# A change to a kernel

A Trainium2 kernel in raw Bass. Each change is traced through the code before it is run; then its result is given, and at the end why.

## The inputs

From the reference program:

~~~python
D_MODEL = 1024
BATCH = 1
SEQ = 512
DEPTH = 2
N_META = 16
D_FF = 2816
NORM_EPS = 1e-6
NEG_INF = -1e30
SWA_Q_HEADS = 8
SWA_KV_HEADS = 2
SWA_HEAD_DIM = 64
SWA_WINDOW = 128
SWA_BLOCK = 128
REL_BUCKETS = 32
REL_MAX_DIST = 128
SWA_Q_DIM = SWA_Q_HEADS * SWA_HEAD_DIM
SWA_KV_DIM = SWA_KV_HEADS * SWA_HEAD_DIM
DN_HEADS = 4
DN_HEAD_DIM = 128
DN_DIM = DN_HEADS * DN_HEAD_DIM
DN_CONV = 4
DN_CHUNK = 64
GLA_HEADS = 4
GLA_KEY_DIM = D_MODEL // 2
GLA_VAL_DIM = D_MODEL
GLA_GATE_RANK = 16
GLA_GATE_NORM = 16.0
GLA_CHUNK = 64
N_EVEN = (DEPTH + 1) // 2
N_ODD = DEPTH // 2
EVEN_IN_SIZES = (SWA_Q_DIM, SWA_KV_DIM, SWA_KV_DIM, DN_DIM, DN_DIM, DN_DIM, DN_DIM, DN_HEADS, DN_HEADS)
EVEN_IN_DIM = sum(EVEN_IN_SIZES)
EVEN_MIX_DIM = SWA_Q_DIM + DN_DIM
ODD_IN_SIZES = (GLA_KEY_DIM, GLA_KEY_DIM, GLA_VAL_DIM, GLA_VAL_DIM, GLA_GATE_RANK)
ODD_IN_DIM = sum(ODD_IN_SIZES)
kernel_name = "hybrid_swa_deltanet_gla_macaron"
_drawn_inputs = setup_inputs
def setup_inputs(seed: int = 0) -> dict:
    key = jax.random.key(seed)
    ks = jax.random.split(key, 24)
    f32 = jnp.float32
    def nrm(k, shape, fan_in):
        return jax.random.normal(k, shape, f32) * fan_in ** -0.5
    dt = jnp.exp(jax.random.uniform(ks[10], (N_EVEN, DN_HEADS), f32) * (math.log(0.1) - math.log(0.001))
                 + math.log(0.001))
    return {
        "x": jax.random.normal(ks[0], (BATCH, SEQ, D_MODEL), f32),
        "meta_tokens": jax.random.normal(ks[1], (N_META, D_MODEL), f32),
        "norm_w": 1.0 + 0.02 * jax.random.normal(ks[2], (DEPTH, 6, D_MODEL), f32),
        "ffn_w_gate": nrm(ks[3], (DEPTH, 2, D_MODEL, D_FF), D_MODEL),
        "ffn_w_up": nrm(ks[4], (DEPTH, 2, D_MODEL, D_FF), D_MODEL),
        "ffn_w_down": nrm(ks[5], (DEPTH, 2, D_FF, D_MODEL), D_FF),
        "rel_bias_table": 0.5 * jax.random.normal(ks[6], (REL_BUCKETS, SWA_Q_HEADS), f32),
        "even_w_in": nrm(ks[7], (N_EVEN, D_MODEL, EVEN_IN_DIM), D_MODEL),
        "even_conv_w": nrm(ks[8], (N_EVEN, DN_CONV, 3 * DN_DIM), DN_CONV),
        "swa_sinks": jax.random.normal(ks[9], (N_EVEN, SWA_Q_HEADS), f32),
        "dn_a_log": jnp.log(jax.random.uniform(ks[11], (N_EVEN, DN_HEADS), f32, 1.0, 16.0)),
        "dn_dt_bias": dt + jnp.log(-jnp.expm1(-dt)),
        "dn_norm_w": 1.0 + 0.02 * jax.random.normal(ks[12], (N_EVEN, DN_HEAD_DIM), f32),
        "even_w_out": nrm(ks[13], (N_EVEN, EVEN_MIX_DIM, D_MODEL), EVEN_MIX_DIM),
        "odd_w_in": nrm(ks[14], (N_ODD, D_MODEL, ODD_IN_DIM), D_MODEL),
        "gla_w_gate_up": nrm(ks[15], (N_ODD, GLA_GATE_RANK, GLA_KEY_DIM), GLA_GATE_RANK),
        "gla_b_gate": 0.1 * jax.random.normal(ks[16], (N_ODD, GLA_KEY_DIM), f32),
        "gla_norm_w": 1.0 + 0.02 * jax.random.normal(ks[17], (N_ODD, GLA_VAL_DIM // GLA_HEADS), f32),
        "odd_w_out": nrm(ks[18], (N_ODD, GLA_VAL_DIM, D_MODEL), GLA_VAL_DIM),
    }
def setup_inputs(seed=0):
    import zlib
    import numpy as np
    out = dict(_drawn_inputs(seed))
    spreads = {}
    factors = {'swa_sinks': 4.274, 'dn_norm_w': 3.105, 'gla_norm_w': 5.699}
    for name, (base, spread) in spreads.items():
        noise = np.random.default_rng([zlib.crc32(name.encode()), seed]).standard_normal(out[name].shape)
        drawn = base * np.exp(spread * noise) if base else spread * noise
        out[name] = __import__('jax').numpy.asarray(drawn.astype(out[name].dtype))
    for name, factor in factors.items():
        out[name] = (out[name] * factor).astype(out[name].dtype)
    return out
~~~

## The kernel

This version passes the check below. Parts that the changes do not touch are left out, as marked.

~~~python
from contextlib import ExitStack
import numpy as np
import concourse.bass as bass
from concourse import mybir
ACT = mybir.ActivationFunctionType
ALU = mybir.AluOpType
AX = mybir.AxisListType
F32 = mybir.dt.float32
F32R = mybir.dt.float32r
P = 128
META = 16
SEQ = 512
TOK = META + SEQ
D = 1024
DT = D // P
FF = 2816
FT = FF // P
FH = FT // 2
# ... lines 19 to 22 left out
QH, KVH, HD = 8, 2, 64
GRP = QH // KVH
NBLK = SEQ // P
DH = 4
CONV = 4
GH = 4
# ... lines 29 to 34 stand in the diff
RANK = 16
DN_DIM = 128
CONST_LOADS = 11
# ... lines 38 to 40 left out
TAIL = "tail"
# ... lines 42 to 70 left out
        cols = first + np.arange(len(rel))
# ... lines 72 to 85 left out
class Phase:
    def __init__(self, kind, layer, slots, cols, before, ffn=None):
        self.kind, self.layer, self.slots, self.cols, self.ffn = kind, layer, slots, cols, ffn
        self.slot0 = before["slots"]
        self.evac0 = before["evac"]
        self.f0 = before["f"]
        self.x0 = before["x"]
        self.a0 = before["a"]
        before["slots"] += slots
        if kind in ("gu", "in"):
            before["evac"] += slots
        if kind == "gu":
            before["a"] += slots // 2
# ... lines 99 to 112 stand in the diff
def plan(stop=None):
    n = {"slots": 0, "evac": 0, "f": 0, "x": 0, "a": 0}
    steps = []
    norms = 0
    sums = 0
# ... lines 118 to 124 stand in the diff
            n["x"] += DT
    norm(0, None, 0, False, FULL)
    for layer in range(2):
        cols = FULL
        for ffn in range(2):
            if ffn:
                cols = TAIL if layer else FULL
            steps.append(("dense", Phase("gu", layer, 2 * FT, cols, n, ffn=ffn)))
# ... lines 133 to 149 left out
def halves(cols):
    if cols == TAIL:
        return [(META, SEQ)]
    return [(0, HALF), (HALF, HALF)]
def token_cols(tile, cols):
    if cols == TAIL:
        return tile[:, META:TOK]
    return tile.rearrange("p (a b) -> p a b", a=2)
# ... lines 158 to 164 stand in the diff
            step.after = next((s for k, s in steps[at:] if k == "norm"), None)
    return steps
class Core:
    def __init__(self, nc, ctx, steps):
        self.nc, self.steps = nc, steps
        self.phases = [s for kind, s in steps if kind == "dense"]
        last = [s for kind, s in steps if kind == "norm"][-1]
        self.h_total = last.h0 + DT
        def sb(name, shape, dt=F32):
            return ctx.enter_context(nc.sbuf_tensor(name, shape, dt))
        def sem(name):
            return ctx.enter_context(nc.semaphore(name))
        self.h = sb("h", [P, DT, TOK])
        self.w_hl = sb("w_hl", [P, RING, 2, FH * P], F32R)
        self.stage = sb("stage", [P, 2, FH * P])
        self.rinv = sb("rinv", [P, TOK])
        self.sq_sum = sb("sq_sum", [P, TOK])
        self.t_gate = sb("t_gate", [P, TOK])
        self.t_up = sb("t_up", [P, TOK])
        self.ident = sb("ident", [P, P])
        self.ones = sb("ones", [P, P])
        self.norm_cols = sb("norm_cols", [P, 12 * DT])
# ... lines 187 to 192 stand in the diff
        self.acts = sb("acts", [P, 2, FT, TOK], F32R)
        self.psum = ctx.enter_context(nc.psum_tensor("psum", [P, 8, 512], F32))
        self.f_down = self.at("f_down", [P, DT, TOK], self.x_at)
        self.f_mix = self.at("f_mix", [P, DT, TOK], self.arena)
        at = self.arena
        def rows_at(name, rows, width):
            nonlocal at
            buf = self.at(name, [rows, width], at)
# ... lines 201 to 219 left out
        self.f_out = sem("f_out")
        self.sq_made = sem("sq_made")
        self.sq_added = sem("sq_added")
        self.sum_ready = sem("sum_ready")
# ... lines 224 to 229 stand in the diff
        self.consts_in = sem("consts_in")
        self.consts_set = sem("consts_set")
        self.cols_ready = sem("cols_ready")
# ... lines 233 to 236 left out
        self.out_flip = sem("out_flip")
        self.out_left = sem("out_left")
        self.out_right = sem("out_right")
# ... lines 240 to 245 stand in the diff
    def at(self, name, shape, offset, dt=F32):
        return self.nc.alloc_sbuf_tensor_at(name, shape, dt, offset=offset)
    def slot_kind(self, g):
        for p in self.phases:
            if p.slot0 <= g < p.slot0 + p.slots:
                if p.kind == "in" and g == p.slot0 + p.slots - 1:
                    return DT, RANK if p.layer else EVEN_GATES
                return (FH if p.kind == "down" else DT), P
        return None
class Slot:
    def __init__(self, phase, i, u, off=0):
        self.i, self.u, self.off = i, u, off
        self.base = phase.slot0 + u + off
        self.local = i * RING + (u + off)
        self.ring = self.base % RING
        self.stage = self.base % 2
        self.pair = self.ring
        self.peeled = isinstance(i, int)
        self.twice = phase.twice
# ... lines 265 to 270 left out
def walk(core, phase, engine, step, ahead=0):
# ... lines 272 to 286 left out
def split_hi(core, act, slot, kind):
    act.wait_ge(core.w_landed[slot.stage], slot.landed())
    if not slot.peeled or slot.count() > RING:
        act.wait_ge(core.slot_used, slot.count(RING))
    act.activation(weights(core.w_hl[:, slot.ring, 0, :], *kind), weights(core.stage[:, slot.stage, :], *kind),
                   ACT.Copy).then_inc(core.w_hi, 1)
def split_lo(core, dve, slot, kind):
# ... lines 294 to 296 left out
def split_ahead(core, engine, half, phase, i, u):
    slot = Slot(phase, i, u, AHEAD)
    g = phase.slot0 + (i * RING if isinstance(i, int) else RING) + u + AHEAD
    kind = core.slot_kind(g)
    if kind:
        half(core, engine, slot, kind)
# ... lines 303 to 305 left out
    for kind, phase in core.steps:
# ... lines 307 to 313 left out
def load_slot(core, sp, a, phase, i, u):
# ... lines 315 to 321 left out
    elif phase.kind == "down":
        w = a["ffn_w_down"][phase.layer, phase.ffn]
        half = u % 2
# ... lines 325 to 331 left out
    tiles = FH if phase.kind == "down" else DT
# ... lines 333 to 342 left out
    for part, moved in ((0, 0), (0, 1), (1, 0)):
        lhs = core.w_hl[:, slot.ring, part, w_tile * P:(w_tile + 1) * P]
        for b, (t0, n) in enumerate(halves(phase.cols)):
# ... lines 346 to 349 left out
def tensor_dense(core, pe, phase):
# ... lines 351 to 353 left out
    if phase.kind == "down":
        def step(i, u):
# ... lines 356 to 359 left out
            if u % 2 == 0:
                if isinstance(i, int) and i == 0:
                    pe.wait_ge(k.scaled, phase.evac0 - RING + 1 + u)
                else:
                    pe.wait_ge(k.f_out, m + (phase.f0 - 1))
            for kk in range(FH):
                kt = (u % 2) * FH + kk
                if isinstance(i, int) and i == 0 and u < 2:
                    pe.wait_ge(k.act_lo, phase.a0 - FT + kt + 1)
                op = products(k, pe, phase, slot, kt, kk, k.acts, kt == 0, kt == FT - 1)
            op.then_inc(k.slot_used, 1)
        walk(k, phase, pe, step)
# ... lines 372 to 377 stand in the diff
            slot.out_pair = slot.pair
        for kt in range(DT):
            pe.wait_ge(k.x_lo, phase.x0 - DT + kt + 1)
            for slot in group:
# ... lines 382 to 387 stand in the diff
    def step(i, u):
        if early and isinstance(i, int) and i == 0 and u < RING - 1:
            return
# ... lines 391 to 397 stand in the diff
                pe.wait_ge(k.scaled, i * RING + (u + phase.evac0 - RING + 1))
        for kt in range(DT):
            op = products(k, pe, phase, slot, kt, kt, k.x_hl, kt == 0, kt == DT - 1)
# ... lines 401 to 411 stand in the diff
    pe.wait_ge(k.consts_in, 16 * CONST_LOADS)
    pe.transpose(k.psum[:, 0, 0:12 * DT], k.rows_norm[0:12 * DT, :], k.ident[0:12 * DT, 0:12 * DT])
    pe.transpose(k.psum[:, 1, 0:VEC_ROWS], k.rows_vec[0:VEC_ROWS, :], k.ident[0:VEC_ROWS, 0:VEC_ROWS])
    pe.matmul(k.psum[0:QH, 2, 0:512], k.table[:], k.bucket_hot[:, 0:512], start=True, stop=True)
    pe.matmul(k.psum[0:QH, 3, 0:V_ALL - 512], k.table[:], k.bucket_hot[:, 512:V_ALL], start=True,
              stop=True).then_inc(k.cols_flip, 1)
    pe.wait_ge(k.tok_in, 32)
    for kt in range(DT):
        pair = (kt + 2) % RING
        if kt >= 2:
            pe.wait_ge(k.h_new, max(kt - RING + 1, 1))
            pe.wait_ge(k.cols_ready, 4)
        pe.transpose(k.psum[:, 2 * pair, 0:META], k.rows_meta[0:META, kt * P:(kt + 1) * P], k.ident[0:META, 0:META])
        for b in range(NBLK):
            at = META + b * P if b < 2 else (b - 2) * P
            op = pe.transpose(k.psum[:, 2 * pair + b // 2, at:at + P], k.rows_x[:, b, kt * P:(kt + 1) * P], k.ident[:])
        op.then_inc(k.tok_flip, 1)
    pe.wait_ge(k.h_new, DT)
    for kind, step in k.steps:
        if kind == "dense":
# ... lines 432 to 439 stand in the diff
            odd_tensor(k, pe, step)
    for b in range(NBLK):
# ... lines 442 to 444 left out
        for kt in range(DT):
# ... lines 446 to 452 left out
def bank_cols(core, pair, cols):
    if cols == TAIL:
        return core.psum[:, 2 * pair, 0:SEQ]
    return core.psum[:, 2 * pair:2 * pair + 2, 0:HALF]
def root(core, act, norm, n, half):
    k = core
    act.wait_ge(k.sum_ready, n + 1)
# ... lines 460 to 469 stand in the diff
        act.wait_ge(k.h_new, norm.h0 + kt + 1)
        tile = k.h[:, kt, norm.t0:TOK]
        col = norm.pre_col + kt
# ... lines 473 to 486 stand in the diff
            if u % 2 == 0:
                act.wait_ge(k.scaled, slot.local + (phase.evac0 + 1))
                act.activation(token_cols(k.t_gate[:, :], phase.cols), token_cols(k.t_gate[:, :], phase.cols),
                               ACT.Silu).then_inc(k.gate_silu, 1)
            else:
                act.wait_ge(k.act_full, t + (phase.a0 + 1))
                act.activation(token_cols(tile_at(k.acts[:, 0], t), phase.cols), token_cols(k.t_up[:, :], phase.cols),
                               ACT.Copy).then_inc(k.act_hi, 1)
        elif phase.kind == "down" and u % 2:
            pair = (phase.slot0 + u - 1) % RING
            result_tile(k, act, phase, slot, pair, i * 2 + u // 2, u // 2, k.f_down)
        elif phase.kind == "out":
            result_tile(k, act, phase, slot, slot.pair, slot.local, u % 2, k.f_mix)
    walk(k, phase, act, step, AHEAD)
def tile_at(buf, t):
    if isinstance(t, int):
        return buf[:, t, :]
    return buf[:, bass.ds(t, 1), :].rearrange("p a t -> p (a t)")
def result_tile(core, act, phase, slot, pair, m, odd, buf):
    k, norm = core, phase.after
# ... lines 507 to 513 stand in the diff
    scale = k.norm_cols[:, col:col + 1] if isinstance(m, int) else k.norm_cols[:, bass.ds(col, 1)]
    act.activation(token_cols(tile_at(buf, m), phase.cols), src, ACT.Copy, scale=scale).then_inc(k.f_out, 1)
def scalar_program(core, act):
    k = core
    act.wait_ge(k.cols_flip, 1)
    act.activation(k.norm_cols[:, :], k.psum[:, 0, 0:12 * DT], ACT.Copy).then_inc(k.cols_ready, 1)
    act.activation(k.vec_cols[:, 0:VEC_ROWS], k.psum[:, 1, 0:VEC_ROWS], ACT.Copy).then_inc(k.cols_ready, 1)
    act.activation(k.bias_row[0:QH, 0:512], k.psum[0:QH, 2, 0:512], ACT.Copy).then_inc(k.cols_ready, 1)
    act.activation(k.bias_row[0:QH, 512:V_ALL], k.psum[0:QH, 3, 0:V_ALL - 512], ACT.Copy).then_inc(k.cols_ready, 1)
# ... lines 523 to 526 left out
    for kind, step in k.steps:
# ... lines 528 to 535 left out
    for b in range(NBLK):
        act.wait_ge(k.out_flip, 2 * b + 1)
        act.activation(k.rows_out[:, b, 0:512], k.psum[:, 4 * (b % 2), :], ACT.Copy).then_inc(k.out_left, 1)
def vector_norm(core, dve, norm):
# ... lines 540 to 550 stand in the diff
        dve.scalar_tensor_tensor(k.x_hl[:, 1, kt, t0:TOK], k.h[:, kt, t0:TOK], k.norm_cols[:, col:col + 1],
                                 k.x_hl[:, 0, kt, t0:TOK].bitcast(F32), ALU.mult, ALU.subtract).then_inc(k.x_lo, 1)
    for kt in range(DT):
        if norm.post_sum is not None:
            if kt == 0:
# ... lines 556 to 567 stand in the diff
    k = core
    def step(i, u):
        slot = Slot(phase, i, u)
        src = bank_cols(k, slot.pair, phase.cols)
        rinv = token_cols(k.rinv[:, :], phase.cols)
        if phase.kind not in ("gu", "in"):
# ... lines 574 to 581 stand in the diff
            if slot.peeled and slot.local == phase.slots - 1:
                rows = RANK if phase.layer else EVEN_GATES
            if slot.peeled:
                tile = k.proj[phase.layer][0:rows, slot.local, :]
                src = k.psum[0:rows, 2 * slot.pair:2 * slot.pair + 2, 0:HALF]
                rinv = token_cols(k.rinv[0:rows, :], phase.cols)
            else:
                tile = tile_at(k.proj[phase.layer], slot.local)
            dve.tensor_tensor(token_cols(tile, FULL), src, rinv, ALU.mult).then_inc(k.scaled, 1)
        elif u % 2 == 0:
            dve.tensor_tensor(token_cols(k.t_gate[:, :], phase.cols), src, rinv, ALU.mult).then_inc(k.scaled, 1)
        else:
# ... lines 594 to 597 left out
            dve.tensor_tensor(up, src, rinv, ALU.mult).then_inc(k.scaled, 1)
# ... lines 599 to 609 left out
def vector_program(core, dve):
    k = core
    dve.memset(k.ones[:, :], 1.0).then_inc(k.consts_set, 1)
    dve.memset(k.eps[:, 0:1], EPS).then_inc(k.consts_set, 1)
    dve.memset(k.eps[:, 1:2], 4 * EPS).then_inc(k.consts_set, 1)
    dve.memset(k.eps[:, 2:3], DN_DIM * EPS).then_inc(k.consts_set, 1)
    dve.memset(k.table[BUCKETS:BUCKETS + 1, :], MASKED).then_inc(k.consts_set, 1)
    for kt in range(DT):
        pair = (kt + 2) % RING
        dve.wait_ge(k.tok_flip, kt + 1)
        dve.tensor_copy(k.h[:, kt, 0:META + 2 * P], k.psum[:, 2 * pair, 0:META + 2 * P])
        dve.tensor_copy(k.h[:, kt, META + 2 * P:TOK], k.psum[:, 2 * pair + 1, 0:2 * P]).then_inc(k.h_new, 1)
    for u in range(AHEAD):
        split_lo(k, dve, Slot(k.phases[0], 0, u), (DT, P))
    for kind, step in k.steps:
        if kind == "dense":
            vector_dense(k, dve, step)
        elif kind == "norm":
            vector_norm(k, dve, step)
        elif step.layer == 0:
            even_vector(k, dve, step)
        else:
            odd_vector(k, dve, step)
# ... lines 633 to 642 stand in the diff
                pool.wait_ge(k.sum_ready, n)
            pool.wait_ge(k.sq_made, DT * n + 1)
# ... lines 645 to 652 stand in the diff
        (k.ident[:, :], a["masks"][:, C_ID:C_ID + P]),
        (k.rows_norm[0:12 * DT, :], a["norm_w"].rearrange("l n (k p) -> (l n k) p", p=P)),
        (k.rows_vec[0:48, :], a["even_conv_w"][0].rearrange("c (k p) -> (c k) p", p=P)),
# ... lines 656 to 662 left out
        (k.heads[:, QH + DH:QH + 2 * DH], a["dn_dt_bias"][0:1, :].broadcast_to([P, DH])),
# ... lines 664 to 666 left out
        pool.dma_start(dst, src).then_inc(k.consts_in, 16)
    pool.wait_ge(k.cols_ready, 4)
    pool.dma_start(a["bias_scratch"], k.bias_row[0:QH, :]).then_inc(k.bias_stored, 16)
# ... lines 670 to 678 stand in the diff
            odd_gpsimd(k, pool, step, a)
    pool.wait_ge(k.bias_stored, 16)
Q_TILE, K_TILE, V_TILE, DN_TILE, Z_TILE, GATE_TILE = 0, 4, 5, 6, 18, 22
# ... lines 682 to 684 left out
class Even:
    def __init__(self, core):
        at, a, x = core.at, core.arena, core.x_at
# ... lines 688 to 693 left out
        self.bias = at("bias", [P, QH, BANDS], tail)
# ... lines 695 to 742 left out
        self.spread_set = core.sem("e_spread_set")
# ... lines 744 to 792 left out
def even_gpsimd(core, pool, mix, a):
    k, e = core, core.even
    pool.wait_ge(k.slot_used, mix.slots)
# ... lines 796 to 811 left out
def even_tensor(core, pe, mix):
# ... lines 813 to 815 left out
    for c, (t0, n) in enumerate(BLOCKS):
# ... lines 817 to 831 left out
        t0, n = BLOCKS[b]
# ... lines 833 to 843 left out
    for i, (b, kv) in enumerate(UNITS):
        if i + 1 < len(UNITS):
            scores(i + 1)
        t0, n = BLOCKS[b]
# ... lines 848 to 861 left out
        for odd in range(2):
            out = ps[HD * odd:HD * (odd + 1), 7, :].rearrange("p (g q) -> p g q", q=P)[:, 0:2, 0:n]
            for j, w in enumerate(pieces):
                block = 0 if j == 0 else (1 if b == 1 else b - 2 + j)
# ... lines 866 to 870 left out
def even_scalar(core, act, mix):
# ... lines 872 to 874 left out
    act.activation(e.v_rows[0:META, 0, :], ps[0:META, 4, 0:P], ACT.Copy).then_inc(e.v_rows_set, 1)
    act.activation(e.v_rows[:, 1:4, :], ps[:, 4, P:4 * P].rearrange("p (c d) -> p c d", d=P), ACT.Copy)\
        .then_inc(e.v_rows_set, 1)
    act.activation(e.v_rows[:, 4, :], ps[:, 5, 0:P], ACT.Copy).then_inc(e.v_rows_set, 1)
    for t in range(3 * DH):
        conv_first(k, e, act, t, mix)
    for i, (b, kv) in enumerate(UNITS):
# ... lines 882 to 893 left out
        act.activation(spread_cols(e.probs_t[0:META, i % 2, 0, :], n), spread_cols(ps[0:META, 4, :], n),
                       ACT.Copy).then_inc(e.p_copied, 1)
# ... lines 896 to 898 left out
        else:
            act.activation(st[:, 3, 0:1], st[:, 3, 0:1], ACT.Copy).then_inc(e.p_copied, 1)
        act.wait_ge(e.o_made, i + 1)
        t0 = BLOCKS[b][0]
        act.activation(e.o_swa[:, 2 * kv:2 * kv + 2, t0:t0 + n],
                       ps[:, 7, :].rearrange("p (g q) -> p g q", q=P)[:, 0:2, 0:n], ACT.Copy).then_inc(e.o_copied, 1)
# ... lines 905 to 907 left out
def conv_first(k, e, act, t, mix):
# ... lines 909 to 911 left out
    act.activation(e.conv[:, t, :], e.proj[:, DN_TILE + t, :], ACT.Copy,
                   scale=k.vec_cols[:, col:col + 1]).then_inc(e.conv_first, 1)
def conv_taps(k, e, dve, pair):
    for back in range(1, CONV):
        for t in (2 * pair, 2 * pair + 1):
# ... lines 917 to 923 left out
            dve.scalar_tensor_tensor(out, e.proj[:, DN_TILE + t, 0:TOK - back], k.vec_cols[:, col:col + 1], out,
                                     ALU.mult, ALU.add).then_inc(e.conv_tap, 1)
def even_vector(core, dve, mix):
    k, e = core, core.even
    ps = k.psum
    for h in range(QH):
        dve.wait_ge(e.bias_flip, h + 1)
        dve.tensor_copy(e.bias[:, h, :], ps[:, h % 4, 0:BANDS]).then_inc(e.bias_set, 1)
# ... lines 932 to 935 left out
    scale = HD ** -0.5
    steps = 0
    for i, (b, kv) in enumerate(UNITS):
# ... lines 939 to 957 left out
        dve.tensor_reduce(st[:, 0, :], sc[:, :, 0:width], AX.X, ALU.max).then_inc(e.swa_dve, 1)
# ... lines 959 to 966 left out
        dve.tensor_tensor(st[:, 4, :], st[:, 2, :], st[:, 3, :], ALU.add).then_inc(e.swa_dve, 1)
        dve.wait_ge(e.swa_dve, 5 * i + 4)
        dve.reciprocal(st[:, 5, :], st[:, 4, :]).then_inc(e.swa_dve, 1)
# ... lines 970 to 976 left out
LEVEL_ITEMS = [(lv, c) for lv in range(1, LEVELS) for c in range(NBLK + 1) if (1 << lv) < BLOCKS[c][1]]
class Chain:
    def __init__(self, engine, sem):
        self.engine, self.sem, self.n = engine, sem, 0
# ... lines 981 to 993 left out
def even_gpsimd_delta(k, e, pool):
    pool.wait_ge(e.masks_in, 32)
    pool.wait_ge(e.gates_set, 1)
    for c, (t0, n) in enumerate(BLOCKS):
        for q, (mask, gate) in enumerate(SPREADS):
# ... lines 999 to 1002 left out
            pool.tensor_tensor(heads_view(e.wide[:, j % 2, :], n, n), over_heads(m, n, n),
                               along(e.gates[0:n, gate, c, :], n, n), ALU.mult).then_inc(e.spread_set, 1)
    for c, (t0, n) in enumerate(BLOCKS):
# ... lines 1006 to 1008 left out
        buf = k.t_up if c % 2 else k.t_gate
        pool.tensor_tensor(heads_view(buf[:, 0:DH * P], n, n), heads_view(e.a_t[:, c], n, n),
                           over_heads(e.masks[0:n, M_LVL, 0:n], n, n), ALU.mult).then_inc(e.level_mask, 1)
    for j, (lv, c) in enumerate(LEVEL_ITEMS):
        n = BLOCKS[c][1]
        at = j + NBLK + 1
# ... lines 1015 to 1018 left out
        buf = k.t_up if at % 2 else k.t_gate
# ... lines 1020 to 1022 left out
    for c, (t0, n) in enumerate(BLOCKS):
# ... lines 1024 to 1027 left out
def even_tensor_delta(k, e, pe, mix):
    ps = k.psum
    pe.wait_ge(e.p_copied, 2 * len(UNITS))
    for c, (t0, n) in enumerate(BLOCKS):
# ... lines 1032 to 1037 left out
        for c, (t0, n) in enumerate(BLOCKS):
# ... lines 1039 to 1041 left out
    for c, (t0, n) in enumerate(BLOCKS):
        for q in range(4):
            pe.wait_ge(e.spread_set, 4 * c + q + 1)
# ... lines 1045 to 1064 left out
    for c, (t0, n) in enumerate(BLOCKS):
# ... lines 1066 to 1072 left out
    def middle(j):
# ... lines 1074 to 1076 left out
        before = [i for i, (_, other) in enumerate(LEVEL_ITEMS[:j]) if other == c]
        if before:
            pe.wait_ge(e.x_set, before[-1] + 1)
        if j >= 2:
            pe.wait_ge(e.x_mid_set, j - 1)
        buf = k.t_up if (NBLK + 1 + j) % 2 else k.t_gate
# ... lines 1083 to 1101 left out
    for c, (t0, n) in enumerate(BLOCKS):
# ... lines 1103 to 1129 left out
    for c, (t0, n) in enumerate(BLOCKS):
# ... lines 1131 to 1153 left out
    for c, (t0, n) in enumerate(BLOCKS):
# ... lines 1155 to 1159 left out
def even_scalar_delta(k, e, act, mix):
    ps = k.psum
    for t in range(3 * DH):
        act.wait_ge(e.conv_tap, 2 * (CONV - 1) * (t // 2) + 2 * (CONV - 2) + t % 2 + 1)
        act.activation(e.conv[:, t, :], e.conv[:, t, :], ACT.Silu).then_inc(e.conv_done, 1)
        if t < 2 * DH:
# ... lines 1166 to 1168 left out
            act.activation((k.t_up if t % 2 else k.t_gate)[:, :], e.conv[:, t, :], ACT.Square).then_inc(e.conv_sq, 1)
    for h in range(DH):
        act.activation(e.proj[:, Z_TILE + h, :], e.proj[:, Z_TILE + h, :], ACT.Silu).then_inc(e.z_silu, 1)
    g = e.gates
    act.wait_ge(e.gates_raw, 3)
    act.activation(g[:, G_B], g[:, G_B], ACT.Exp, scale=-1.0).then_inc(e.gates_act, 1)
# ... lines 1175 to 1177 left out
    act.activation(g[:, G_A], g[:, G_A], ACT.Ln, bias=k.ones[:, 0:1]).then_inc(e.gates_act, 1)
    act.wait_ge(e.gates_raw, 4)
    act.activation(g[:, G_RQ], g[:, G_SQ], ACT.Sqrt, bias=k.eps[:, 2:3], scale=float(DN_DIM)).then_inc(e.gates_act, 1)
    act.activation(g[:, G_RK], g[:, G_SK], ACT.Sqrt, bias=k.eps[:, 0:1]).then_inc(e.gates_act, 1)
    for c, (t0, n) in enumerate(BLOCKS):
# ... lines 1183 to 1193 left out
    for c, (t0, n) in enumerate(BLOCKS):
# ... lines 1195 to 1197 left out
    for j, (lv, c) in enumerate(LEVEL_ITEMS):
        n = BLOCKS[c][1]
        act.wait_ge(e.x_mid, j + 1)
        before = [i for i, (_, other) in enumerate(LEVEL_ITEMS[:j]) if other == c]
        if before:
            act.wait_ge(e.x_step, before[-1] + 1)
# ... lines 1204 to 1206 left out
    for c, (t0, n) in enumerate(BLOCKS):
# ... lines 1208 to 1213 left out
    for c, (t0, n) in enumerate(BLOCKS):
# ... lines 1215 to 1219 left out
        act.activation(e.o_dn[:, :, t0:t0 + n], src, ACT.Copy).then_inc(e.o_dn_set, 1)
    act.wait_ge(e.o_sums, NBLK + 1)
    act.activation(g[0:META, G_SQ, 0], ps[0:META, 6, 0:DH], ACT.Sqrt, bias=k.eps[0:META, 0:1], scale=1.0 / DN_DIM)
    act.activation(g[:, G_SQ, 1:], ps[:, 6, DH:(NBLK + 1) * DH].rearrange("p (c h) -> p c h", h=DH), ACT.Sqrt,
                   bias=k.eps[:, 0:1], scale=1.0 / DN_DIM).then_inc(e.o_roots, 1)
    for kt in range(DT):
# ... lines 1226 to 1230 left out
        act.activation(k.x_hl[:, 0, kt, :], tile, ACT.Copy).then_inc(k.x_hi, 1)
def even_vector_delta(k, e, dve, mix):
# ... lines 1233 to 1257 left out
    dve.reciprocal(g[:, G_RQ:G_RQ + 2], g[:, G_RQ:G_RQ + 2]).then_inc(e.gates_set, 1)
    dve.wait_ge(e.masks_in, 32)
    for c, (t0, n) in enumerate(BLOCKS):
# ... lines 1261 to 1295 left out
    for c, (t0, n) in enumerate(BLOCKS):
        dve.wait_ge(e.level_mask, c + 1)
        buf = k.t_up if c % 2 else k.t_gate
        dve.tensor_tensor(heads_view(e.inv_t[:, c], n, n), over_heads(k.ident[0:n, 0:n], n, n),
                          heads_view(buf[:, 0:DH * P], n, n), ALU.subtract).then_inc(e.x_first, 1)
# ... lines 1301 to 1307 left out
    for c, (t0, n) in enumerate(BLOCKS):
# ... lines 1309 to 1319 left out
    for c, (t0, n) in enumerate(BLOCKS):
# ... lines 1321 to 1336 left out
    dve.reciprocal(g[:, G_SK], g[:, G_SQ]).then_inc(e.o_gates, 1)
    dve.wait_ge(e.o_dn_set, NBLK + 1)
    for c, (t0, n) in enumerate(BLOCKS):
# ... lines 1340 to 1348 left out
    for kt in range(DT):
        dve.wait_ge(k.x_hi, mix.x0 + kt + 1)
# ... lines 1351 to 1353 left out
VD = 2 * P
NORM_GATE = 16.0
CHUNKS = [(0, 0, 0, META)] + [(1 + s // 2, CH * (s % 2), META + s * CH, CH) for s in range(SEQ // CH)]
class Odd:
    def __init__(self, core):
        at, a, x = core.at, core.arena, core.x_at
# ... lines 1360 to 1363 left out
        self.squares = at("gla_squares", [P, 2, 2 * GH, P], free)
# ... lines 1365 to 1369 left out
        self.cols = at("gla_cols", [P, 2 * NBLK * GH + GH * len(CHUNKS)], free + 11 * tile + 16384)
# ... lines 1371 to 1409 left out
def odd_gpsimd(core, pool, mix, a):
    k, o = core, core.odd
    pool.wait_ge(k.slot_used, mix.slots)
# ... lines 1413 to 1421 left out
def odd_tensor(core, pe, mix):
# ... lines 1423 to 1427 left out
        for b, (t0, n) in enumerate(halves(FULL)):
# ... lines 1429 to 1432 left out
    for c, (t0, n) in enumerate(BLOCKS):
# ... lines 1434 to 1440 left out
    for c, (t0, n) in enumerate(BLOCKS):
# ... lines 1442 to 1463 left out
    for s, (c, r0, t0, n) in enumerate(CHUNKS):
# ... lines 1465 to 1491 left out
    for c in range(NBLK):
# ... lines 1493 to 1495 left out
        pe.matmul(ps[:, c % 2, :], k.ones[:], o.diag[:, c % 2, :], start=True, stop=True).then_inc(o.s_diag_used, 1)
def chunk_ends(tile):
    return tile[:, META:TOK].rearrange("p (s t) -> p s t", t=CH)[:, :, CH - 1:CH]
def odd_scalar(core, act, mix):
    k, o = core, core.odd
    ps, proj = k.psum, o.proj
    for h in range(GH):
        act.wait_ge(o.s_gate_lin, h + 1)
        act.activation(token_cols(o.ex[:, h, :], FULL), bank_cols(k, h, FULL), ACT.Identity,
                       bias=k.vec_cols[:, 48 + h:49 + h]).then_inc(o.s_gate_x, 1)
    for pair in range(GH // 2):
# ... lines 1507 to 1511 left out
        for h in heads:
            u = o.ex[:, 4 + h % 2, :]
            act.wait_ge(o.s_gate_exp, h + 1)
            act.activation(u, u, ACT.Ln, bias=k.ones[:, 0:1]).then_inc(o.s_gate_log, 1)
# ... lines 1516 to 1518 left out
        for h in heads:
            cum, scale = o.ex[:, h, :], 1.0 / NORM_GATE
# ... lines 1521 to 1529 left out
            act.activation(u, u, ACT.Exp, scale=scale).then_inc(o.s_grown, 1)
        for c in ((2, 3) if pair == 0 else (4,)):
            value_rows(k, o, act, c)
    for c, (t0, n) in enumerate(BLOCKS):
        act.wait_ge(o.s_k_flip, c + 1)
        act.activation(o.k_rows[0:n, c, :], ps[0:n, 4 + c % 2, :], ACT.Copy).then_inc(o.s_k_set, 1)
    for j in range(2 * GH):
        g = proj[:, GG + j, META:TOK]
        act.activation(g, g, ACT.Silu).then_inc(o.s_g_silu, 1)
    for s, (c, r0, t0, n) in enumerate(CHUNKS):
# ... lines 1540 to 1545 left out
        act.activation(o.squares[:, c % 2, :, r0:r0 + n], src, ACT.Square).then_inc(o.s_o_sq, 1)
        act.activation(proj[:, GV:GV + 2 * GH, t0:t0 + n], src, ACT.Copy).then_inc(o.s_o_set, 1)
    act.wait_ge(o.s_o_sums, NBLK)
    act.activation(o.roots, ps[:, 6, 0:NBLK * GH].rearrange("p (c h) -> p c h", h=GH), ACT.Sqrt, bias=k.eps[:, 0:1],
                   scale=1.0 / VD).then_inc(o.s_o_roots, 1)
    for kt in range(DT):
        act.wait_ge(o.s_o_full, kt + 1)
        act.activation(k.x_hl[:, 0, kt, META:TOK], proj[:, GV + kt, META:TOK], ACT.Copy).then_inc(k.x_hi, 1)
def value_rows(k, o, act, c):
    n = BLOCKS[c][1]
    act.wait_ge(o.s_v_flip, c + 1)
    act.activation(o.v_rows[0:n, c, :].rearrange("p (b q) -> p b q", b=2), k.psum[0:n, 2 * (c % 2):2 * (c % 2) + 2, :],
                   ACT.Copy).then_inc(o.s_v_set, 1)
def odd_vector(core, dve, mix):
# ... lines 1560 to 1562 left out
    for pair in range(GH // 2):
# ... lines 1564 to 1574 left out
        for h in heads:
            x, u = o.ex[:, h, :], o.ex[:, 4 + h % 2, :]
            dve.wait_ge(o.s_gate_min, h + 1)
            dve.tensor_tensor_scan(x, o.keep[:, :], x, 0.0, ALU.mult, ALU.add).then_inc(o.s_cum, 1)
# ... lines 1579 to 1613 left out
    dve.reciprocal(o.inverse, o.roots).then_inc(o.s_o_inverse, 1)
# ... lines 1615 to 1617 left out
        t0 = META + c * P
# ... lines 1619 to 1628 left out
    for kt in range(DT):
        if kt + 1 < DT:
            gated(kt + 1)
        dve.wait_ge(k.x_hi, mix.x0 + kt + 1)
# ... lines 1633 to 1637 left out
def trunk(nc, a, stop=None):
    steps = linked(plan(stop))
    with ExitStack() as ctx:
        core = Core(nc, ctx, steps)
        block = ctx.enter_context(nc.Block())
# ... lines 1643 to 1665 left out
    arrays.update(masks=masks, bucket_hot=hot, scan_keep=scan)
# ... lines 1667 to 1673 left out
~~~

## The check

Each version is built for the chip and then run in the instruction-level simulator with its race detector on. The run must end, and the outputs must be finite and agree with the reference within bounds. A version can fail by a data race, a semaphore race, a deadlock, NaN or inf, wrong values, a read of memory that it has not written, or a refusal by the build. The simulator fills memory that was never written with NaN and refuses most reads of bytes that still belong to an earlier tile.

## Change 1, to the kernel above

~~~diff
--- before.py
+++ after.py
@@ -29,6 +29,7 @@
 CH = 64
 RING = 4
 AHEAD = 3
+POOL_SCALES = 3
 EVEN_TILES = 22
 EVEN_GATES = 2 * DH
 ODD_TILES = 24
@@ -99,14 +100,20 @@
         if kind in ("down", "out"):
             before["f"] += DT
 class Norm:
-    def __init__(self, layer, post, pre, half, cols, h0, x0, sum0, pair, last):
+    def __init__(self, layer, post, pre, half, cols, h0, x0, sum0, pair, last, sum_pair):
         self.post_col = None if post is None else (6 * layer + post) * DT
         self.pre_col = None if pre is None else (6 * layer + pre) * DT
         self.half, self.cols, self.h0, self.x0, self.pair, self.last = half, cols, h0, x0, pair, last
         self.f0 = h0 - DT
         self.post_sum = None if post is None else sum0
         self.pre_sum = None if pre is None else sum0 + (post is not None)
+        self.posts = max(h0 // DT - 1, 0)
+        self.post_added = None if post is None else DT * sum0 - self.posts
+        self.pre_added = None if pre is None else DT * self.pre_sum - (self.posts + (post is not None))
+        self.sum_pair = sum_pair
+        self.copy_pair = None if pre is None else (pair + RING - 1) % RING
         self.t0 = META if cols == TAIL else 0
+        self.blocks, self.block = (SEQ // P, P) if cols == TAIL else (6, TOK // 6)
 class Mix:
     def __init__(self, layer, x0, evac0, slots):
         self.layer, self.x0, self.evac0, self.slots = layer, x0, evac0, slots
@@ -118,7 +125,8 @@
     def norm(layer, post, pre, half, cols, last=False):
         nonlocal norms, sums
         steps.append(("norm", Norm(layer, post, pre, half, cols, h0=norms * DT, x0=n["x"], sum0=sums,
-                                   pair=(n["slots"] + RING - 1) % RING, last=last)))
+                                   pair=(n["slots"] + RING - 1) % RING, last=last,
+                                   sum_pair=(n["slots"] + (RING - 1 if half else RING - 2)) % RING)))
         norms += 1
         sums += (post is not None) + (pre is not None)
         if pre is not None:
@@ -158,7 +166,12 @@
 def linked(steps):
     queries = [s.slot0 for k, s in steps if k == "dense" and s.kind == "in" and s.layer == 0]
     twice = [first + t for first in queries for t in range(QH // KVH)]
+    inverses = 0
     for at, (kind, step) in enumerate(steps):
+        if kind == "norm" and step.pre_sum is not None:
+            step.next = steps[at + 1][1]
+            step.inverses = inverses
+            inverses += 1
         if kind == "dense":
             step.before = next((s for k, s in reversed(steps[:at]) if k == "norm"), None)
             step.twice = twice
@@ -187,6 +200,7 @@
         self.vec_cols = sb("vec_cols", [P, 64])
         self.heads = sb("heads", [P, QH + 2 * DH])
         self.eps = sb("eps", [P, 4])
+        self.by_token = sb("by_token", [P, 2, 6])
         self.x_at = (nc.sbuf_base + 31) // 32 * 32
         self.x_hl = sb("x_hl", [P, 2, DT, TOK], F32R)
         self.arena = (nc.sbuf_base + 31) // 32 * 32
@@ -224,6 +238,12 @@
         self.root_ready = sem("root_ready")
         self.rinv_ready = sem("rinv_ready")
         self.f_scaled = sem("f_scaled")
+        self.f_scaled_pool = sem("f_scaled_pool")
+        self.inverse_ready = sem("inverse_ready")
+        self.spread_set = sem("spread_set")
+        self.spread_ready = sem("spread_ready")
+        self.spread_copied = sem("spread_copied")
+        self.table_set = sem("table_set")
         self.h_new = sem("h_new")
         self.x_hi = sem("x_hi")
         self.x_lo = sem("x_lo")
@@ -240,6 +260,7 @@
         self.out_stored = sem("out_stored")
         self.w_landed = [sem("w_landed_0"), sem("w_landed_1")]
         self.sem = sem
+        self.tables = 0
         self.even = Even(self)
         self.odd = Odd(self)
         self.proj = [self.even.proj, self.odd.proj]
@@ -372,6 +393,8 @@
         return
     early = phase.kind != "out"
     if early:
+        if phase.before.post_sum is not None:
+            pe.wait_ge(k.spread_copied, phase.before.posts + 1)
         group = [Slot(phase, 0, u) for u in range(RING - 1)]
         for slot in group:
             weights_ready(slot)
@@ -382,6 +405,8 @@
                 op = products(k, pe, phase, slot, kt, kt, k.x_hl, kt == 0, kt == DT - 1)
                 if kt == DT - 1:
                     op.then_inc(k.slot_used, 1)
+        if phase.before.post_sum is not None:
+            pe.wait_ge(k.f_scaled, phase.before.posts * (DT - POOL_SCALES) + DT - POOL_SCALES)
         token_sum(k, pe, phase.before, phase.before.pre_sum)
     else:
         pe.wait_ge(k.x_lo, phase.x0)
@@ -391,7 +416,9 @@
         slot = Slot(phase, i, u)
         slot.out_pair = slot.pair
         weights_ready(slot)
-        if not (isinstance(i, int) and i == 0):
+        if early and isinstance(i, int) and i == 0:
+            pe.wait_ge(k.root_ready, phase.before.pre_sum + 1)
+        elif not (isinstance(i, int) and i == 0):
             if phase.kind == "out":
                 pe.wait_ge(k.f_out, i * RING + (u + phase.f0 - RING + 1))
             else:
@@ -401,11 +428,37 @@
         op.then_inc(k.slot_used, 1)
     walk(k, phase, pe, step)
 def token_sum(core, pe, norm, n):
-    pe.wait_ge(core.sq_added, DT * (n + 1))
+    pe.wait_ge(core.sq_added, norm.pre_added + DT)
     for b, (t0, w) in enumerate(halves(norm.cols)):
         op = pe.matmul(core.psum[:, 2 * norm.pair + b, 0:w], core.ones[:], core.sq_sum[:, t0:t0 + w],
                        start=True, stop=True)
     op.then_inc(core.sum_ready, 1)
+def token_factors(core, pe, norm):
+    k, n = core, norm.post_sum
+    squares = (k.sq_sum, k.t_up)
+    pe.wait_ge(k.f_out, norm.f0 + (DT if norm.half else DT - 1))
+    for part, buf in enumerate(squares):
+        if part == 0:
+            pe.wait_ge(k.sq_added, norm.post_added + DT - 1)
+        else:
+            pe.wait_ge(k.sq_made, DT * (n + 1))
+        for c in range(norm.blocks):
+            t0 = norm.t0 + c * norm.block
+            at = part * norm.blocks + c
+            op = pe.matmul(k.psum[0:norm.block, 2 * norm.sum_pair, at:at + 1], buf[:, t0:t0 + norm.block],
+                           k.ones[:, 0:1], start=True, stop=True)
+    op.then_inc(k.sum_ready, 1)
+    pe.wait_ge(k.spread_set, norm.posts + 1)
+    pe.wait_ge(k.f_out, norm.f0 + DT)
+    cols = norm.blocks * norm.block
+    for pair in (norm.pair, norm.copy_pair):
+        if pair is None:
+            break
+        for b, (t0, w) in enumerate(halves(norm.cols)):
+            at = b * cols // len(halves(norm.cols))
+            op = pe.matmul(k.psum[:, 2 * pair + b, 0:w], k.ones[0:norm.block, :], k.t_gate[0:norm.block, at:at + w],
+                           start=True, stop=True)
+        op.then_inc(k.spread_ready, 1)
 def tensor_program(core, pe):
     k = core
     pe.wait_ge(k.consts_set, 5)
@@ -432,8 +485,7 @@
             tensor_dense(k, pe, step)
         elif kind == "norm":
             if step.post_sum is not None:
-                pe.wait_ge(k.f_out, step.f0 + DT)
-                token_sum(k, pe, step, step.post_sum)
+                token_factors(k, pe, step)
         elif step.layer == 0:
             even_tensor(k, pe, step)
         else:
@@ -460,10 +512,22 @@
     act.activation(token_cols(k.rinv[:, :], norm.cols), bank_cols(k, norm.pair, norm.cols), ACT.Sqrt,
                    bias=k.eps[:, 1:2] if half else k.eps[:, 0:1],
                    scale=(4.0 if half else 1.0) / D).then_inc(k.root_ready, 1)
+def load_table(core, act, func):
+    core.tables += 1
+    if core.tables > 1:
+        act.wait_ge(core.table_set, core.tables - 1)
+    act.activation(core.eps[0:1, 3:4], core.eps[0:1, 0:1], func).then_inc(core.table_set, 1)
 def scalar_norm(core, act, norm):
     k = core
     if norm.post_sum is not None:
-        root(k, act, norm, norm.post_sum, norm.half)
+        act.wait_ge(k.inverse_ready, 2 * norm.posts + 1)
+        act.activation(k.by_token[0:norm.block, 0, 0:norm.blocks], k.by_token[0:norm.block, 1, 0:norm.blocks], ACT.Sqrt,
+                       bias=k.eps[0:norm.block, 1:2] if norm.half else k.eps[0:norm.block, 0:1],
+                       scale=(4.0 if norm.half else 1.0) / D).then_inc(k.root_ready, 1)
+        if norm.pre_sum is not None:
+            act.wait_ge(k.spread_ready, 2 * norm.posts + 2)
+            act.activation(token_cols(k.rinv[:, :], norm.cols), bank_cols(k, norm.copy_pair, norm.cols), ACT.Copy)\
+                .then_inc(k.spread_copied, 1)
     if norm.pre_sum is None:
         return
     for kt in range(DT):
@@ -473,14 +537,21 @@
         act.activation(k.x_hl[:, 0, kt, norm.t0:TOK], tile, ACT.Copy,
                        scale=k.norm_cols[:, col:col + 1]).then_inc(k.x_hi, 1)
         if kt >= 2:
-            act.wait_ge(k.sq_added, DT * norm.pre_sum + kt - 1)
+            act.wait_ge(k.sq_added, norm.pre_added + kt - 1)
         buf = k.t_up if kt % 2 else k.t_gate
         act.activation(buf[:, norm.t0:TOK], tile, ACT.Square).then_inc(k.sq_made, 1)
+    split_ahead(k, act, split_hi, norm.next, 0, 0)
     root(k, act, norm, norm.pre_sum, False)
+    if norm.next.kind == "gu":
+        load_table(k, act, ACT.Silu)
 def scalar_dense(core, act, phase):
     k = core
+    early = phase.kind in ("gu", "in")
+    if not early:
+        load_table(k, act, ACT.Sqrt)
     def step(i, u):
-        split_ahead(k, act, split_hi, phase, i, u)
+        if not (early and isinstance(i, int) and i + u == 0):
+            split_ahead(k, act, split_hi, phase, i, u)
         slot = Slot(phase, i, u)
         if phase.kind == "gu":
             t = i * 2 + u // 2
@@ -507,7 +578,7 @@
     src = bank_cols(k, pair, phase.cols)
     act.wait_ge(k.slot_used, slot.count())
     if not (isinstance(m, int) and m < 2):
-        act.wait_ge(k.sq_added, m + (DT * norm.post_sum - 1))
+        act.wait_ge(k.sq_added, m + (norm.post_added - 1))
     squares = k.t_up if odd else k.t_gate
     act.activation(token_cols(squares[:, :], phase.cols), src, ACT.Square).then_inc(k.sq_made, 1)
     col = norm.post_col + m
@@ -540,11 +611,26 @@
     k, t0 = core, norm.t0
     if norm.post_sum is not None:
         f = k.f_down if norm.half else k.f_mix
+        n, blocks = norm.block, norm.blocks
+        dve.wait_ge(k.sum_ready, norm.post_sum + 1)
+        part = k.psum[0:n, 2 * norm.sum_pair, 0:2 * blocks]
+        dve.tensor_reduce(k.by_token[0:n, 1, 0:blocks], part.rearrange("p (a b) -> p b a", a=2), AX.X, ALU.add)\
+           .then_inc(k.inverse_ready, 1)
         dve.wait_ge(k.root_ready, norm.post_sum + 1)
-        dve.reciprocal(k.rinv[:, t0:TOK], k.rinv[:, t0:TOK]).then_inc(k.rinv_ready, 1)
-        dve.wait_ge(k.rinv_ready, norm.post_sum + 1)
+        dve.reciprocal(k.by_token[0:n, 0, 0:blocks], k.by_token[0:n, 0, 0:blocks]).then_inc(k.inverse_ready, 1)
+        dve.wait_ge(k.inverse_ready, 2 * norm.posts + 2)
+        dve.tensor_tensor(k.t_gate[0:n, 0:blocks * n].rearrange("p (b q) -> p b q", q=n),
+                          k.ident[0:n, 0:n].unsqueeze(1).broadcast_to([n, blocks, n]),
+                          k.by_token[0:n, 0, 0:blocks].unsqueeze(2).broadcast_to([n, blocks, n]), ALU.mult)\
+           .then_inc(k.spread_set, 1)
+        dve.wait_ge(k.spread_ready, 2 * norm.posts + 1)
+        shared = POOL_SCALES if norm.pre_sum is not None else 0
+        scaled0 = norm.posts * (DT - POOL_SCALES)
     def scale_f(kt):
-        dve.tensor_tensor(f[:, kt, t0:TOK], f[:, kt, t0:TOK], k.rinv[:, t0:TOK], ALU.mult).then_inc(k.f_scaled, 1)
+        if kt >= DT - shared:
+            return
+        tile = token_cols(f[:, kt, :], norm.cols)
+        dve.tensor_tensor(tile, tile, bank_cols(k, norm.pair, norm.cols), ALU.mult).then_inc(k.f_scaled, 1)
     def lo(kt):
         dve.wait_ge(k.x_hi, norm.x0 + kt + 1)
         col = norm.pre_col + kt
@@ -556,12 +642,16 @@
                 scale_f(0)
             if kt + 1 < DT:
                 scale_f(kt + 1)
-            dve.wait_ge(k.f_scaled, norm.f0 + kt + 1)
+            if kt < DT - shared:
+                dve.wait_ge(k.f_scaled, scaled0 + kt + 1)
+            else:
+                dve.wait_ge(k.f_scaled_pool, norm.posts * POOL_SCALES + kt - (DT - POOL_SCALES) + 1)
             dve.tensor_tensor(k.h[:, kt, t0:TOK], k.h[:, kt, t0:TOK], f[:, kt, t0:TOK], ALU.add).then_inc(k.h_new, 1)
         if norm.pre_sum is not None and kt:
             lo(kt - 1)
     if norm.pre_sum is not None:
         lo(DT - 1)
+        split_ahead(k, dve, split_lo, norm.next, 0, 0)
         dve.wait_ge(k.root_ready, norm.pre_sum + 1)
         dve.reciprocal(k.rinv[:, t0:TOK], k.rinv[:, t0:TOK]).then_inc(k.rinv_ready, 1)
 def vector_dense(core, dve, phase):
@@ -574,8 +664,7 @@
             split_ahead(k, dve, split_lo, phase, i, u)
             return
         if slot.peeled and slot.local == 0:
-            split_ahead(k, dve, split_lo, phase, i, u)
-            dve.wait_ge(k.rinv_ready, phase.before.pre_sum + 1)
+            dve.wait_ge(k.rinv_ready, phase.before.inverses + 1)
         dve.wait_ge(k.slot_used, slot.count())
         if phase.kind == "in":
             rows = P
@@ -633,10 +722,10 @@
     for b in range(NBLK):
         dve.wait_ge(k.out_flip, 2 * b + 2)
         dve.tensor_copy(k.rows_out[:, b, 512:D], k.psum[:, 4 * (b % 2) + 1, :]).then_inc(k.out_right, 1)
-def add_squares(core, pool, n, cols):
+def add_squares(core, pool, n, cols, added, tiles):
     k = core
     t0 = META if cols == TAIL else 0
-    for m in range(DT):
+    for m in range(tiles):
         buf = (k.t_up if m % 2 else k.t_gate)[:, t0:TOK]
         if m == 0:
             if n:
@@ -645,8 +734,15 @@
             pool.tensor_copy(k.sq_sum[:, t0:TOK], buf).then_inc(k.sq_added, 1)
         else:
             pool.wait_ge(k.sq_made, DT * n + m + 1)
-            pool.wait_ge(k.sq_added, DT * n + m)
+            pool.wait_ge(k.sq_added, added + m)
             pool.tensor_tensor(k.sq_sum[:, t0:TOK], k.sq_sum[:, t0:TOK], buf, ALU.add).then_inc(k.sq_added, 1)
+def scale_results(core, pool, norm):
+    k = core
+    pool.wait_ge(k.spread_copied, norm.posts + 1)
+    f = k.f_down if norm.half else k.f_mix
+    for kt in range(DT - POOL_SCALES, DT):
+        tile = f[:, kt, norm.t0:TOK]
+        pool.tensor_tensor(tile, tile, k.rinv[:, norm.t0:TOK], ALU.mult).then_inc(k.f_scaled_pool, 1)
 def gpsimd_program(core, pool, a):
     k = core
     rows = [
@@ -670,9 +766,11 @@
     for kind, step in k.steps:
         if kind == "norm":
             if step.post_sum is not None:
-                add_squares(k, pool, step.post_sum, step.cols)
+                add_squares(k, pool, step.post_sum, step.cols, step.post_added, DT - 1)
             if step.pre_sum is not None:
-                add_squares(k, pool, step.pre_sum, step.cols)
+                if step.post_sum is not None:
+                    scale_results(k, pool, step)
+                add_squares(k, pool, step.pre_sum, step.cols, step.pre_added, DT)
         elif kind == "mix" and step.layer == 0:
             even_gpsimd(k, pool, step, a)
         elif kind == "mix":
~~~

### Trace

1. Hunks in order.
- `POOL_SCALES = 3`.
- `Norm` gains `posts`, `post_added`, `pre_added`, `sum_pair`, `copy_pair`, `blocks`, `block`. `plan` passes `sum_pair`. `linked` sets `next` and `inverses`.
- SBUF `by_token` [128,2,6]; six semaphores; the `tables` counter.
- `tensor_dense`: waits on `spread_copied`, `f_scaled`, `root_ready`.
- `token_sum` gets a new count. New `token_factors`: per-token sums to `sum_pair`, spread to `pair` and `copy_pair`.
- `load_table` on `eps[0:1,3:4]`. `scalar_norm`: small Sqrt, copy to `rinv`, slot 3 split moved before `root`.
- `scalar_dense` and `result_tile`: split skipped once, new base count.
- `vector_norm`: reduce, reciprocal, diagonal in `t_gate`, scaling from PSUM for five tiles. The split moves here from `vector_dense`.
- Pool adds 7 post squares and scales tiles 5..7.

2. `sq_added` counts. First norm: `posts` 0, `pre_added` 0, 8 adds, total 8. Second: `post_added` = 8*1-0 = 8, 7 adds give 15; `pre_added` = 16-1 = 15, total 23. Third: sum0 = 3, posts = 1, 24-1 = 23. They agree. `result_tile` at m=7 waits post_added+6, which is tile 5 added to the sum, so `t_up` is free. The eighth square stays in `t_up`, and PE reads it after `sq_made >= DT*(n+1)`.

3. Which banks can the sums hit? Let S be the slots so far. After "down" the results used pairs S+0 and S+2 mod 4; `sum_pair` = `pair` = S+3, and the wait is f_out +8. After "out" `sum_pair` = S+2 is the pair of tile 6, and f_out +7 says tile 6 has been copied out, while ACT may still read tile 7 in S+3: different banks. The spread then writes S+3 and S+2 after `spread_set` and f_out +8. DVE's reduce of the sums precedes its `spread_set` increment and is awaited through `inverse_ready` and `root_ready`. No bank is shared at once.

4. Shapes. FULL: 6 blocks of 88 = 528, the width of `t_gate`; halves read at 0 and 264. TAIL: 4 of 128 = 512, one bank. Sum columns 0..11 or 0..7 are all written on 88 or 128 partitions, and `"p (a b) -> p b a"` adds column c to column blocks+c. The diagonal times ones gives each token's factor on all partitions. Each start flag clears bits, not data, as the Trainium skill's PSUM page says, and no column accumulates over instructions, so earlier columns survive. Scale and bias (4/D with 4*EPS for half) are those of `root`.

5. Who touches `t_gate` around the diagonal? Pool's read of tile 6 is inside post_added+7, which PE awaits before `sum_ready`; DVE waits for that. PE's reads end at `spread_ready` 2*posts+2, and ACT awaits that before its next square. In the last norm there is one spread and ACT writes no square. `t_up` is read by PE before `sum_ready`, again ahead of ACT's next write. Closed.

6. Does PE's next phase overwrite PSUM still being read? The early group uses S, S+1, S+2. S+2 is `copy_pair`: `pe.wait_ge(k.spread_copied, posts + 1)` stands before it. S+3 is read by DVE for tiles 0..4: PE waits f_scaled posts*5+5 before `token_sum`. Slot 3 then writes S+3 as well. Moving its weight split ahead of `root` removes the ordering that the split carried; `pe.wait_ge(k.root_ready, pre_sum + 1)` replaces it.

7. The last norm scales all eight from PSUM while the final transposes may start. Slots: 44+16+23+8+44+16 = 151 and 44+16+25+8+44+16 = 153, 304 in all, so pair = 3, banks 6 and 7. The output reads name `4 * (b % 2)` and the next one: banks 0, 1, 4, 5. No overlap even if PE starts per tile. Its f_scaled base is 5*5 = 25, matching five earlier norms of 5.

8. `rinv`. ACT copies the factors, Pool reads them for tiles 5..7, and ACT's `root` overwrites them. Pool's scaling precedes its pre squares in its queue; the last pre add feeds `sum_ready`, which `root` awaits. Pool's queue order alone is no barrier between its cores, by the skill's GPSIMD page, but every instruction here keeps each partition on its own core, and the add's completion semaphore follows that core's earlier share. `rinv_ready` now rises once per pre norm; `inverses` is 0, 1, 2 and so on.

9. `f_down` lies on `x_hl[:, 0]`. Can ACT's x_hi write destroy a result tile too soon? It writes tile kt after h_new h0+kt+1, the add that read f[kt]. For kt 5..7 that add waits `f_scaled_pool` posts*3+kt-4: 1, 2, 3. `f_mix` in the arena is reused by later phases only after these adds. Closed.

10. Is there a cycle? DVE tile 5 needs Pool's scaling, which needs `spread_copied`, which needs PE's second spread, which needs `spread_set`, which DVE issued before any tile. Pool scales before its squares, while ACT makes squares 0 and 1 unaided and waits for Pool only from kt=2. The split in the norm waits for a landed stage and for the previous phase's last slot, both behind. DVE splits after `lo(DT-1)`, and ACT's half needs nothing DVE does later. DVE's remaining split condition is among left-out lines; local 0 had its own branch before, and of that branch the split call alone is removed.

11. `load_table` writes an unused eps column, reading column 0, memset before PE's `consts_set` wait and so before `cols_flip`. Successive writes wait on `table_set` 1, 2 and on. by_token rows 0 and 1 pass between ACT and DVE with waits each way; reads stay inside the written 88 or 128 rows.

12. Space: h 16896, w_hl 45056, stage 11264, four token rows 8448, ident and ones 1024, columns and heads 704, eps 16, x_hl 33792, acts 92928: 210128 bytes, plus 48 gives 210176, and alignment adds at most a few dozen, against about 212,800. The overlays' far ends are in left-out lines. Operands: Pool touches only SBUF, DVE takes one PSUM input, everything is fp32 starting at partition 0.

13. The riskiest new access is PE's reuse of the pair that DVE scales from. It is closed by the `f_scaled` wait before `token_sum` and the `root_ready` wait before slot 3. Nothing found fails; the forecast is a pass, with left-out lines as the remaining doubt.

Verdict before the run: it passes the check (chance of passing: 84 in 100).

### Result

The version passed the check.

## Why change 1 passed

A near version failed with a data race:

~~~text
RaceCondition: Single-core race (core 0)
READ(sq_sum) without proper synchronization with prior op WRITE(sq_sum) which is Pool instruction #33, but this READ is only synchronized with Pool instructions through #32.
Prior Instruction I-11645 :  PL TensorTensor wait:S[sq_added]>=15 out=[dt.float32@sq_sum_set:[[528, 128], [1, 528]]] in=[dt.float32@sq_sum_set:[[528, 128], [1, 528]], dt.float32@t_up_set:[[528, 128], [1, 528]]] op=AluOpType.add  update:S[sq_added]++1
[cut]
~~~

From that version to this one (the hunks that bear on the fault; 5 others are left out):

~~~diff
--- before.py
+++ after.py
@@ -108,6 +108,9 @@
         self.post_sum = None if post is None else sum0
         self.pre_sum = None if pre is None else sum0 + (post is not None)
-        self.posts = h0 // DT - 1
+        self.posts = max(h0 // DT - 1, 0)
+        self.post_added = None if post is None else DT * sum0 - self.posts
+        self.pre_added = None if pre is None else DT * self.pre_sum - (self.posts + (post is not None))
         self.sum_pair = sum_pair
+        self.copy_pair = None if pre is None else (pair + RING - 1) % RING
         self.t0 = META if cols == TAIL else 0
         self.blocks, self.block = (SEQ // P, P) if cols == TAIL else (6, TOK // 6)
@@ -425,5 +429,5 @@
     walk(k, phase, pe, step)
 def token_sum(core, pe, norm, n):
-    pe.wait_ge(core.sq_added, DT * (n + 1))
+    pe.wait_ge(core.sq_added, norm.pre_added + DT)
     for b, (t0, w) in enumerate(halves(norm.cols)):
         op = pe.matmul(core.psum[:, 2 * norm.pair + b, 0:w], core.ones[:], core.sq_sum[:, t0:t0 + w],
@@ -436,5 +440,5 @@
     for part, buf in enumerate(squares):
         if part == 0:
-            pe.wait_ge(k.sq_added, DT * (n + 1) - 1)
+            pe.wait_ge(k.sq_added, norm.post_added + DT - 1)
         else:
             pe.wait_ge(k.sq_made, DT * (n + 1))
@@ -531,5 +538,5 @@
                        scale=k.norm_cols[:, col:col + 1]).then_inc(k.x_hi, 1)
         if kt >= 2:
-            act.wait_ge(k.sq_added, DT * norm.pre_sum + kt - 1)
+            act.wait_ge(k.sq_added, norm.pre_added + kt - 1)
         buf = k.t_up if kt % 2 else k.t_gate
         act.activation(buf[:, norm.t0:TOK], tile, ACT.Square).then_inc(k.sq_made, 1)
@@ -572,5 +579,5 @@
     act.wait_ge(k.slot_used, slot.count())
     if not (isinstance(m, int) and m < 2):
-        act.wait_ge(k.sq_added, m + (DT * norm.post_sum - 1))
+        act.wait_ge(k.sq_added, m + (norm.post_added - 1))
     squares = k.t_up if odd else k.t_gate
     act.activation(token_cols(squares[:, :], phase.cols), src, ACT.Square).then_inc(k.sq_made, 1)
@@ -716,8 +723,8 @@
         dve.wait_ge(k.out_flip, 2 * b + 2)
         dve.tensor_copy(k.rows_out[:, b, 512:D], k.psum[:, 4 * (b % 2) + 1, :]).then_inc(k.out_right, 1)
-def add_squares(core, pool, n, cols):
+def add_squares(core, pool, n, cols, added, tiles):
     k = core
     t0 = META if cols == TAIL else 0
-    for m in range(DT):
+    for m in range(tiles):
         buf = (k.t_up if m % 2 else k.t_gate)[:, t0:TOK]
         if m == 0:
@@ -728,5 +735,5 @@
         else:
             pool.wait_ge(k.sq_made, DT * n + m + 1)
-            pool.wait_ge(k.sq_added, DT * n + m)
+            pool.wait_ge(k.sq_added, added + m)
             pool.tensor_tensor(k.sq_sum[:, t0:TOK], k.sq_sum[:, t0:TOK], buf, ALU.add).then_inc(k.sq_added, 1)
 def scale_results(core, pool, norm):
@@ -760,9 +767,9 @@
         if kind == "norm":
             if step.post_sum is not None:
-                add_squares(k, pool, step.post_sum, step.cols)
+                add_squares(k, pool, step.post_sum, step.cols, step.post_added, DT - 1)
             if step.pre_sum is not None:
                 if step.post_sum is not None:
                     scale_results(k, pool, step)
-                add_squares(k, pool, step.pre_sum, step.cols)
+                add_squares(k, pool, step.pre_sum, step.cols, step.pre_added, DT)
         elif kind == "mix" and step.layer == 0:
             even_gpsimd(k, pool, step, a)
~~~

The easiest break is `sq_sum` in `token_factors`. PE reads it without the last square and takes that square from `t_up`, so Pool must stop after seven adds. `add_squares(k, pool, step.post_sum, step.cols, step.post_added, DT - 1)` does that. PE's wait `norm.post_added + DT - 1` then covers every post add. For the second norm `post_added` is 8 and the seven adds end at 15, which is PE's wait.

In the near version `for m in range(DT)` made eight adds, while PE waited `DT * (n + 1) - 1`, also 15 at n = 1. The eighth add waits `DT * n + m` = 15 as well, so it writes `sq_sum` while PE may read it. The message shows that Pool add: `wait:S[sq_added]>=15`, reading `t_up` and writing `sq_sum`, with the READ ordered only through the previous Pool instruction. The reader is not named; it is likely the PE matmul of part 0. That version could also count the eighth square twice, once in the sum and once from `t_up` (not run).

Dropping one add per post norm moves every later count. `pre_added`, `post_added - 1` and `norm.pre_added + DT` follow it. The deciding rule comes from the code and the message: when one engine reads bytes that another writes, its wait must cover the last write that does not itself wait for the read.

The trace in hindsight. The forecast was right. Step 2 decided it: seven adds end at 15, the pre adds at 23, and the third norm starts from 24-1 = 23, while the eighth square stays in `t_up`. Recounted and agreeing: 304 slots with pair 3, `f_scaled` base 25, Pool waits 1, 2, 3, and 210176 bytes. Step 7 rests on the left-out part of `plan`, step 10 on the left-out split condition, and step 12 on overlays whose ends are not printed. The pass settles these for the checker: no deadlock, no reported race on the pairs reused after the norm, and the build accepts the space. Step 8's argument about Pool cores on the chip is not settled by the run.

To carry over. When a consumer takes the last partial result from its own buffer instead of the running sum, check that the producer's loop loses that add, that the consumer's wait covers the last remaining add, and that every later cumulative count shifts by the adds removed so far.
